# A change to a kernel

A Trainium2 kernel in Tile. Each change is traced through the code before it is run; then its result is given, and at the end why.

## The inputs

From the reference program:

~~~python
D_MODEL = 1024
BATCH = 1
SEQ = 128
DEPTH = 2
DEC_BATCH = 1
DEC_SEQ = 512
PAST_LEN = 128
GRID_W = 64
EPS = 1e-6
MLA_HEADS = 8
MLA_NOPE = 64
MLA_ROPE = 32
MLA_QK = MLA_NOPE + MLA_ROPE
MLA_V = 64
MLA_Q_RANK = 384
MLA_KV_RANK = 256
MLA_WIDTH = MLA_HEADS * MLA_V
ROPE_THETA = 10000.0
ATTN_BLOCK = 128
GDN_HEADS = 4
GDN_DK = 128
GDN_DV = 128
GDN_KW = GDN_HEADS * GDN_DK
GDN_VW = GDN_HEADS * GDN_DV
GDN_CHUNK = 64
CONV_W = 5
CM_GROUPS = 4
CM_CHUNK = 128
CM_WIDTH = 512
CM_GW = CM_WIDTH // CM_GROUPS
N_BRANCH = 3
BRANCH_W = 512
SPLIT_SIZES = (MLA_Q_RANK, MLA_KV_RANK, MLA_ROPE, MLA_WIDTH,
               2 * GDN_KW + GDN_VW, 2 * GDN_HEADS, 2 * GDN_HEADS, GDN_VW,
               CM_WIDTH, CM_WIDTH, CM_WIDTH, N_BRANCH * D_MODEL)
D_IN = sum(SPLIT_SIZES)
kernel_name = "hybrid_mla_gdn_chunkmlp_prefix_diffusion_step"
~~~

The reference program's inputs, by name, type and shape:

~~~text
x_prompt: float32 [1, 128, 1024]
x_sample: float32 [1, 512, 1024]
cache_ckv: float32 [1, 2, 128, 256]
cache_krope: float32 [1, 2, 128, 32]
state_gdn: float32 [1, 2, 2, 4, 128, 128]
c: float32 [1, 1024]
c_ctx: float32 [1024]
norm_g: float32 [2, 1024]
w_mod: float32 [2, 1024, 3072]
b_mod: float32 [2, 3072]
w_in: float32 [2, 1024, 7856]
q_a_norm: float32 [2, 384]
w_uq: float32 [2, 384, 768]
kv_a_norm: float32 [2, 256]
w_ukv: float32 [2, 256, 1024]
q_norm: float32 [2, 96]
k_norm: float32 [2, 96]
conv_w: float32 [2, 5, 1536]
a_log: float32 [2, 2, 4]
dt_bias: float32 [2, 2, 4]
gdn_onorm: float32 [2, 128]
cm_ln_g: float32 [2, 512]
cm_ln_b: float32 [2, 512]
w_s: float32 [2, 4, 128, 128]
b_s: float32 [2, 4, 128]
w_branch: float32 [2, 3, 512, 1024]
w_o: float32 [2, 1024, 1024]
~~~

## The kernel

This version passes the check below. Parts that the changes do not touch are left out, as marked.

~~~python
from contextlib import ExitStack
import concourse.bass as bass
import concourse.tile as tile
from concourse import mybir
from concourse._compat import with_exitstack
F32 = mybir.dt.float32
F32R = mybir.dt.float32r
I32 = mybir.dt.int32
AF = mybir.ActivationFunctionType
ALU = mybir.AluOpType
AX = mybir.AxisListType
PSUM = bass.MemoryType.PSUM
P = 128
NT = 640
NL = 512
HF = 320
KM = 8
DEPTH = 2
NB = {"G": 12, "V": 3, "qkv": 6, "C": 5, "D": 8, "ld": 1, "th": 4, "iv": 7, "Q": 8, "R": 12, "raw": 3, "hi": 4, "lo": 4}
EPS = 1e-6
HP = 100000
QK_SCALE = 96.0 ** -0.5
GELU_C = 0.7978845608028654
GELU_A = 0.044715
B_CQ, B_CKV, B_ZA, B_QKV, B_ZB, B_CU, B_CV, B_ZC, B_GL = 0, 3, 5, 9, 21, 25, 29, 33, 37
BLOCK_COLS = (
# ... lines 27 to 39 left out
def trunk_kernel(ctx: ExitStack, tc: tile.TileContext, a, o, depth=DEPTH, dump=None):
    nc = tc.nc
    V, S, G, PE = nc.vector, nc.scalar, nc.gpsimd, nc.tensor
    const = ctx.enter_context(tc.tile_pool(name="const", bufs=1))
    lay = ctx.enter_context(tc.tile_pool(name="lay", bufs=2))
    sb = ctx.enter_context(tc.tile_pool(name="sb", bufs=2))
    ps = ctx.enter_context(tc.tile_pool(name="ps", bufs=2, space=PSUM))
    uid = [0]
    def T(shape, tag, dt=F32, bufs=None, pool=None):
        uid[0] += 1
        kw = {} if bufs is None else {"bufs": bufs}
        return (pool or sb).tile(shape, dt, tag=tag, name=f"{tag}_{uid[0]}", **kw)
    def pdense():
        return T([P, 512], "dn", pool=ps, bufs=2)
    def p1():
        return T([P, 512], "mm", pool=ps, bufs=2)
    def p2():
        return T([P, 1024], "p2", pool=ps, bufs=2)
    def X(tag, shape, dt=F32):
        return T(shape, tag, dt, bufs=NB[tag])
    def rsqrt(v, y, w):
        V.tensor_scalar(w.bitcast(I32), v.bitcast(I32), 1, None, ALU.logical_shift_right)
        V.tensor_scalar(y.bitcast(I32), w.bitcast(I32), -1.0, float(0x5F3759DF), ALU.mult, ALU.add)
        for _ in range(3):
            V.tensor_tensor(w, v, y, ALU.mult)
            V.scalar_tensor_tensor(w, w, -0.5, y, ALU.mult, ALU.mult)
            V.scalar_tensor_tensor(y, w, 1.5, y, ALU.add, ALU.mult)
        return y
    def R(shape):
        return X("R", shape)
    def dbg(name, t):
        if dump and name in dump:
            nc.sync.dma_start(dump[name], t)
    def cload(name, shape):
        t = T(shape, "c_" + name, pool=const)
        nc.sync.dma_start(t, a[name])
        return t
    cc = cload("cc", [P, KM, 2])
    sel = cload("sel", [P, 2])
    ident = cload("ident", [P, P])
    dram = ctx.enter_context(tc.tile_pool(name="dram", bufs=1, space=bass.MemoryType.DRAM))
    xt = [None] * KM
    xsrc = [a["xT"][:, k, :] for k in range(KM)]
    masks = T([P, 5, P], "c_masks", pool=const)
    LE, GE, GT, LT, ONE = range(5)
    m01 = T([P, 2], "c_m01", pool=const)
    i16 = T([P, 16], "c_i16", pool=const)
    msk16 = T([P, 2, 32], "c_msk16", pool=const)
    cos = T([P, 6, 32], "c_cos", pool=const)
    sin = T([P, 6, 32], "c_sin", pool=const)
    avg = T([P, P], "c_avg", pool=const)
    V.memset(avg, 1.0 / 1024.0)
    s32 = T([P, KM, 32], "c_s32", pool=const)
    V.memset(s32, 0.0)
    cth = T([P, KM, 2], "c_cth", pool=const)
    S.activation(cth, cc, AF.Tanh, scale=0.5)
    V.scalar_tensor_tensor(cth, cth, 1.0, cc, ALU.add, ALU.mult)
    V.tensor_scalar(s32[:, :, 0:2], cth, 0.5, None, ALU.mult)
    def wload(src):
        w = X("raw", [P, 512])
        nc.sync.dma_start(w[:, 0 : src.shape[1]], src)
        return w
    def split_w(w, hi, lo):
        S.copy(hi, w)
        V.tensor_tensor(lo, w, hi, ALU.subtract)
    def wsplit(src, m=P):
        n = src.shape[1]
        w, hi, lo = wload(src), X("hi", [P, 512], F32R), X("lo", [P, 512], F32R)
        with tc.high_priority(HP):
            split_w(w[:, 0:n], hi[:, 0:n], lo[:, 0:n])
        return [(hi[:, c : c + m], lo[:, c : c + m]) for c in range(0, n, m)]
    def mm3(out, ah, al, bh, bl, start, stop):
        PE.matmul(out, ah, bh, start=start, stop=False)
        PE.matmul(out, ah, bl, start=False, stop=False)
        PE.matmul(out, al, bh, start=False, stop=stop)
    def dense(wk, xh, xl, evac, m=P):
        for hf in range(2):
            acc = pdense()
            cs = slice(hf * HF, hf * HF + HF)
            for k, (wh, wl) in enumerate(wk):
                mm3(acc[0:m, 0:HF], wh, wl, xh[k][:, cs], xl[k][:, cs], k == 0, k == len(wk) - 1)
            with tc.high_priority(HP):
                evac(acc[0:m, 0:HF], hf * HF, hf * HF + HF)
    def make_mod(l):
        bm = T([P, 24], "bmod", pool=lay)
        nc.sync.dma_start(bm, a["b_mod"][l])
        ng = T([P, KM], "normg", pool=lay)
        nc.sync.dma_start(ng, a["norm_g"][l])
        mod = T([P, 24, 2], "mod", pool=lay)
        for n in (0, 2, 1, 3, 4, 5):
            acc = pdense()
            for k in range(KM):
                w = wload(a["w_mod"][l, k, :, 512 * n : 512 * n + 512])
                q = 32 * (k % 4)
                PE.matmul(acc[q : q + 32, 0:512], s32[:, k, :], w, start=(k < 4), stop=(k >= 4), tile_position=(0, q))
            rows = X("ld", [P, 512])
            S.copy(rows, acc)
            pm = pdense()
            for j in range(4):
                PE.matmul(pm[:, 2 * j : 2 * j + 2], rows[:, j * P : (j + 1) * P], sel, start=True, stop=True)
            V.tensor_tensor(mod[:, 4 * n : 4 * n + 4, :], pm[:, 0:8].rearrange("p (a b) -> p a b", b=2),
                            bm[:, 4 * n : 4 * n + 4].unsqueeze(2).broadcast_to([P, 4, 2]), ALU.add)
        sc = T([P, KM, 2], "scale", pool=lay)
        V.scalar_tensor_tensor(sc, mod[:, 8:16, :], 1.0, ng.unsqueeze(2).broadcast_to([P, KM, 2]), ALU.add, ALU.mult)
        gate = T([P, KM, 2], "gate", pool=lay)
        V.tensor_scalar(gate, mod[:, 16:24, :], 0.25, None, ALU.mult)
        return mod, sc, gate
    STREAMS = ((0, NL, 0), (NL, NT, 1))
    def make_norm_sum():
        return p2()
    def norm_add(pn, k):
        sq = X("C", [P, NT])
        S.activation(sq, xt[k], AF.Square)
        for hf in range(2):
            PE.matmul(pn[:, 512 * hf : 512 * hf + HF], avg, sq[:, hf * HF : hf * HF + HF], start=(k == 0), stop=(k == KM - 1))
    def make_h(pn, mod, sc):
        rstd, var, scr = X("qkv", [P, 2, HF]), X("qkv", [P, 2, HF]), X("qkv", [P, 2, HF])
        V.tensor_scalar(var, pn.rearrange("p (a b) -> p a b", b=512)[:, :, 0:HF], EPS, None, ALU.add)
        rsqrt(var, rstd, scr)
        rs = rstd.rearrange("p a b -> p (a b)")
        hh, hl = [], []
        for k in range(KM):
            n = X("qkv", [P, NT])
            V.tensor_tensor(n, xt[k], rs, ALU.mult)
            hi = T([P, NT], f"hh{k}", F32R, bufs=1)
            full = X("qkv", [P, NT])
            for c0, c1, s in STREAMS:
                V.tensor_scalar(full[:, c0:c1], n[:, c0:c1], sc[:, k, s : s + 1], mod[:, k, s : s + 1], ALU.mult, ALU.add)
            S.copy(hi, full)
            lo = T([P, NT], f"hl{k}", F32R, bufs=1)
            V.tensor_tensor(lo, full, hi, ALU.subtract)
            hh.append(hi)
            hl.append(lo)
        return hh, hl
    def tanh2(psrc, tag="th"):
        t = X("th", [P, HF])
        S.activation(t, psrc, AF.Tanh, scale=0.5)
        return t
    def split2(f):
        hi = X("D", [P, NT], F32R)
        S.copy(hi, f)
        lo = X("D", [P, NT], F32R)
        V.tensor_tensor(lo, f, hi, ALU.subtract)
        return hi, lo
    def spill(t):
        uid[0] += 1
        d_ = dram.tile([P, NT], F32, tag=f"sp{uid[0]}", name=f"sp{uid[0]}")
        nc.sync.dma_start(d_, t)
        return d_
    def layer(l, mod, sc, gate, hh, hl, mid):
        K = Kern()
        def lvec(name, shape, src=None):
            t = T(shape, "l_" + name, pool=lay)
            nc.sync.dma_start(t, a[name][l] if src is None else src)
            return t
        def win(b, evac):
            dense(wsplit(a["w_in"][l, b, 0]) + wsplit(a["w_in"][l, b, 1]), hh, hl, evac)
# ... lines 197 to 214 left out
        S.activation(ya, ya, AF.Exp, scale=-1.0)
# ... lines 216 to 221 left out
        acc = T([P, 5, 8], "g_acc", bufs=1)
# ... lines 223 to 239 left out
        E = T([P, 5, 5, 8], "g_E", bufs=1)
# ... lines 241 to 247 left out
        def conv_block(j, outs):
# ... lines 249 to 251 left out
            G.memset(buf[:, 646:648], 0.0)
            def evac(acc, c0, c1):
                if c0 == 0:
                    S.copy(buf[:, 2:322], acc)
                else:
                    S.copy(buf[:, 322:514], acc[:, 0:192])
                    S.copy(buf[:, 518:646], acc[:, 192:320])
# ... lines 259 to 268 left out
        def qkv_head(h):
            out = []
            for j in (h, 4 + h, 8 + h):
                t = X("qkv", [P, 5, P])
                conv_block(j, (t[:, 0:4, :], t[:, 4, :]))
                out.append(t)
            return out
        def gdn_head(h, qT, kT, vT):
            Dm = []
            for d in range(2):
                gx = X("G", [P, 5, P])
                mk = masks[:, (LE, GE)[d], :].unsqueeze(1).broadcast_to([P, 5, P])
                V.tensor_tensor(gx, mk, g[:, :, 4 * d + h : 4 * d + h + 1].broadcast_to([P, 5, P]), ALU.mult)
                pd = p2()
                gf = gx.rearrange("p a b -> p (a b)")
                PE.matmul(pd[:, 0:512], masks[:, (GT, LT)[d], :], gf[:, 0:512], start=True, stop=True)
                PE.matmul(pd[:, 512:640], masks[:, (GT, LT)[d], :], gf[:, 512:640], start=True, stop=True)
                D = X("G", [P, 5, P])
                S.activation(D.rearrange("p a b -> p (a b)"), pd[:, 0:640], AF.Exp)
                V.tensor_tensor(D, D, mk, ALU.mult)
                Dm.append(D)
            junk = T([P, P], "junk", bufs=1)
            ssq = T([P, 2, 5], "ssq", bufs=2)
            for w, src in ((0, qT), (1, kT)):
                pk = p2()
                for t in range(5):
                    PE.transpose(pk[:, t * P : (t + 1) * P], src[:, t, :], ident)
# ... lines 296 to 307 left out
            for d in range(2):
# ... lines 309 to 311 left out
                V.tensor_tensor(res[:, d, :], res[:, d, :], br_[:, d, :], ALU.mult)
            pv = p2()
            for t in range(5):
                PE.transpose(pv[:, t * P : (t + 1) * P], vT[:, t, :], ident)
            vt = X("G", [P, 5, P])
            V.tensor_tensor(vt, pv[:, 0:640].rearrange("p (a b) -> p a b", b=P), ir.unsqueeze(2).broadcast_to([P, 5, P]), ALU.mult)
            B = [X("G", [P, 5, P]), X("G", [P, 5, P])]
            at = Dm
            for t in range(5):
                pgm = p2()
                PE.matmul(pgm[:, 0:128], kT[:, t, :], qT[:, t, :], start=True, stop=True)
                PE.matmul(pgm[:, 128:256], kT[:, t, :], kT[:, t, :], start=True, stop=True)
                for d in range(2):
                    V.scalar_tensor_tensor(B[d][:, t, :], pgm[:, 128:256], br2[:, d, t : t + 1], Dm[d][:, t, :], ALU.mult, ALU.mult)
                    V.scalar_tensor_tensor(at[d][:, t, :], pgm[:, 0:128], rk[:, t : t + 1], Dm[d][:, t, :], ALU.mult, ALU.mult)
            Y = inverse(B)
            if h == 0:
                dbg(f"B{l}", B[0])
                dbg(f"Y{l}", Y[0])
                dbg(f"Yb{l}", Y[1])
            vn = [X("V", [P, 5, P]), X("V", [P, 5, P])]
            z = X("V", [P, 5, P])
            st = []
            for d in range(2):
                s0 = T([P, P], "Q", bufs=NB["Q"])
                nc.sync.dma_start(s0, a["state"][l, d, h])
                st.append(s0)
            zdone = [0] * 5
            def vnew(d, t, rp):
                pvn = p1()
                PE.matmul(pvn[:, 0:P], Y[d][:, t, :], rp, start=True, stop=True)
                S.activation(vn[d][:, t, :], pvn[:, 0:P], AF.Copy, scale=br_[:, d, t : t + 1])
                if t != (3, 0)[d]:
                    vs = T([P, P], "Q", bufs=NB["Q"])
                    V.tensor_scalar(vs, pvn[:, 0:P], res[:, d, t : t + 1], None, ALU.mult)
                    return vs
            def att_out(t, acc_z):
                po = p1()
                PE.matmul(po[:, 0:P], at[0][:, t, :], vn[0][:, t, :], start=True, stop=False)
                PE.matmul(po[:, 0:P], at[1][:, t, :], vn[1][:, t, :], start=False, stop=True)
                if acc_z:
                    V.tensor_tensor(z[:, t, :], po[:, 0:P], z[:, t, :], ALU.add)
                else:
                    V.tensor_copy(z[:, t, :], po[:, 0:P])
# ... lines 356 to 401 left out
            for t0, t1 in ((0, 4), (4, 5)):
                n = (t1 - t0) * P
                pz = p1()
                for t in range(t0, t1):
                    PE.transpose(pz[:, (t - t0) * P : (t - t0 + 1) * P], z[:, t, :], ident)
                S.activation(z[:, t0:t1, :].rearrange("p a b -> p (a b)"), pz[:, 0:n], AF.Copy, scale=onorm[:, 0:1])
            brB.append(spill(z.rearrange("p a b -> p (a b)")))
        def inverse(B):
            B32 = X("iv", [P, 10, 32])
            for q in range(4):
                qs = slice(32 * q, 32 * q + 32)
                S.copy(B32[qs, 0:5], B[0][qs, :, qs])
                V.tensor_copy(B32[qs, 5:10], B[1][qs, :, qs])
            B16 = X("iv", [P, 10, 16])
            V.tensor_scalar(B16, B32[:, :, 0:16], m01[:, 0:1], None, ALU.mult)
            V.scalar_tensor_tensor(B16[:, 0:5], B32[:, 0:5, 16:32], m01[:, 1:2], B16[:, 0:5], ALU.mult, ALU.add)
            V.scalar_tensor_tensor(B16[:, 5:10], B32[:, 5:10, 16:32], m01[:, 1:2], B16[:, 5:10], ALU.mult, ALU.add)
            Y16 = X("iv", [P, 10, 16])
            V.tensor_copy(Y16[:, 0:5], i16.unsqueeze(1).broadcast_to([P, 5, 16]))
            V.tensor_copy(Y16[:, 5:10], i16[:, 15::-1].unsqueeze(1).broadcast_to([P, 5, 16]))
            for s in range(15):
                n = 15 - s
                sh = X("iv", [P, 10, 16])
                V.stream_shuffle(sh[:, 0:5, 0:n], B16[:, 0:5, s + 1 : 16], [16 * (j // 16) + s for j in range(32)])
                mir = B16[:, 5:10, 14 - s :: -1] if True else None
                V.stream_shuffle(sh[:, 5:10, 0:n], mir, [16 * (j // 16) + 15 - s for j in range(32)])
                V.tensor_tensor(sh[:, :, 0:n], sh[:, :, 0:n], Y16[:, :, s : s + 1].broadcast_to([P, 10, n]), ALU.mult)
                V.tensor_tensor(Y16[:, :, s + 1 : 16], Y16[:, :, s + 1 : 16], sh[:, :, 0:n], ALU.subtract)
            Ya = X("iv", [P, 10, 32])
            for c in range(2):
                cs = slice(16 * c, 16 * c + 16)
                V.tensor_scalar(Ya[:, 0:5, cs], Y16[:, 0:5], m01[:, c : c + 1], None, ALU.mult)
                V.tensor_scalar(Ya[:, 5:10, cs], Y16[:, 5:10, 15::-1], m01[:, c : c + 1], None, ALU.mult)
            YaT = X("iv", [P, 10, 32])
            V.transpose(YaT, Ya)
            Bm = X("iv", [P, 10, 32])
            for d in range(2):
                V.tensor_tensor(Bm[:, 5 * d : 5 * d + 5], B32[:, 5 * d : 5 * d + 5], msk16[:, d, :].unsqueeze(1).broadcast_to([P, 5, 32]), ALU.mult)
            pa = p2()
            for u in range(10):
                for q in range(4):
                    qs = slice(32 * q, 32 * q + 32)
                    PE.matmul(pa[qs, 32 * u : 32 * u + 32], Bm[qs, u, :], YaT[qs, u, :], start=True, stop=True, tile_position=(32 * q, 32 * q))
            t1 = X("iv", [P, 10, 32])
            S.copy(t1, pa[:, 0:320].rearrange("p (a b) -> p a b", b=32))
            pb = p2()
            for u in range(10):
                for q in range(4):
                    qs = slice(32 * q, 32 * q + 32)
                    PE.matmul(pb[qs, 32 * u : 32 * u + 32], t1[qs, u, :], Ya[qs, u, :], start=True, stop=True, tile_position=(32 * q, 32 * q))
            Y2 = X("iv", [P, 10, 32])
            V.tensor_tensor(Y2, Ya, pb[:, 0:320].rearrange("p (a b) -> p a b", b=32), ALU.subtract)
            Y2T = X("iv", [P, 10, 32])
            V.transpose(Y2T, Y2)
            Y = [X("G", [P, 5, P]), X("G", [P, 5, P])]
            for d in range(2):
                G.memset(Y[d], 0.0)
            YT = X("iv", [P, 5, 64])
            G.memset(YT, 0.0)
            for q in range(4):
                qs = slice(32 * q, 32 * q + 32)
# ... lines 463 to 468 left out
            for t in range(5):
                for b in range(2):
                    a0, a1 = 64 * b, 64 * b + 32
                    s0, s1 = slice(a0, a0 + 32), slice(a1, a1 + 32)
                    cs = slice(32 * t, 32 * t + 32)
                    PE.matmul(pc[s1, cs], B[0][s0, t, s1], Y2T[s0, t, :], start=True, stop=True, tile_position=(a0, a1))
                    PE.matmul(pc[s0, cs], B[1][s1, t, s0], Y2T[s1, 5 + t, :], start=True, stop=True, tile_position=(a1, a0))
            t2 = X("iv", [P, 5, 32])
            S.copy(t2, pc[:, 0:160].rearrange("p (a b) -> p a b", b=32))
            pd = p2()
            for t in range(5):
                for b in range(2):
# ... lines 481 to 491 left out
            for b in range(2):
                s0, s1 = slice(64 * b, 64 * b + 32), slice(64 * b + 32, 64 * b + 64)
                V.tensor_scalar(Y[0][s0, :, s1], v3(pd, s0), -1.0, None, ALU.mult)
                V.tensor_scalar(Y[1][s1, :, s0], v3(pd, s1), -1.0, None, ALU.mult)
            S.mul(YT[32:64, :, 0:32], v3(pe, slice(32, 64)), -1.0)
            S.mul(YT[64:96, :, 32:64], v3(pe, slice(64, 96)), -1.0)
            lo_, up_ = slice(0, 64), slice(64, 128)
            pf = p2()
            for t in range(5):
                cs = slice(64 * t, 64 * t + 64)
                PE.matmul(pf[up_, cs], B[0][lo_, t, up_], YT[lo_, t, :], start=True, stop=True, tile_position=(0, 64))
                PE.matmul(pf[lo_, cs], B[1][up_, t, lo_], YT[up_, t, :], start=True, stop=True, tile_position=(64, 0))
            t3 = X("iv", [P, 5, 64])
            S.copy(t3, pf[:, 0:320].rearrange("p (a b) -> p a b", b=64))
            pg_ = p2()
            for t in range(5):
                cs = slice(64 * t, 64 * t + 64)
# ... lines 509 to 513 left out
        def silu_block(b, tag):
            zt = X(tag, [P, NT])
            def evac(acc, c0, c1):
                th = tanh2(acc)
                V.scalar_tensor_tensor(zt[:, c0:c1], th, 1.0, acc, ALU.add, ALU.mult)
            win(b, evac)
            return zt
        def gelu_block(b, tag):
            gt_ = T([P, NT], tag, bufs=1)
            def evac(acc, c0, c1):
                q_ = X("th", [P, HF])
                S.activation(q_, acc, AF.Square)
                V.scalar_tensor_tensor(q_, q_, 1.0 / GELU_A, acc, ALU.add, ALU.mult)
                S.activation(q_, q_, AF.Tanh, scale=GELU_C * GELU_A)
                V.scalar_tensor_tensor(gt_[:, c0:c1], q_, 1.0, acc, ALU.add, ALU.mult)
            win(b, evac)
            return gt_
# ... lines 531 to 536 left out
        prs = pdense()
# ... lines 538 to 542 left out
        V.tensor_scalar(b2, b2, 0.5, None, ALU.mult)
        V.tensor_scalar(lngh, lng, 0.5, None, ALU.mult)
        heads = [qkv_head(0), qkv_head(1)]
        gdn_head(0, *heads[0])
        gv = [gelu_block(B_CV + q, f"ya{q}") for q in range(4)]
        heads.append(qkv_head(2))
        gdn_head(1, *heads[1])
        vnt = []
        mv = T([P, 5, 2], "mv", bufs=1)
        for t in range(5):
# ... lines 553 to 564 left out
        for t in range(5):
            V.tensor_scalar(vnt[t], vnt[t], mv[:, t, 0:1], lrs[:, t : t + 1], ALU.subtract, ALU.mult)
        cu = [gelu_block(B_CU + q, f"ya{4 + q}") for q in range(4)]
        heads.append(qkv_head(3))
        gdn_head(2, *heads[2])
        brC = []
        for q in range(4):
            zc = silu_block(B_ZC + q, "D")
            V.tensor_tensor(cu[q], cu[q], zc, ALU.mult)
            for t0, t1 in ((0, 4), (4, 5)):
# ... lines 575 to 579 left out
                V.scalar_tensor_tensor(sv[:, 0:n, :], psv[:, 0 : n * P].rearrange("p (a b) -> p a b", b=P), lngh[:, q : q + 1],
                                       b2[:, q, :].unsqueeze(1).broadcast_to([P, n, P]), ALU.mult, ALU.add)
                V.tensor_tensor(cu[q][:, cs], cu[q][:, cs], sv[:, 0:n, :].rearrange("p a b -> p (a b)"), ALU.mult)
            brC.append(cu[q])
        gdn_head(3, *heads[3])
        if mid is not None:
            mid()
        yacc = []
        def branch(n, brs):
            bh, bl = [], []
            for q, f in enumerate(brs):
                if n < 2:
                    u = X("ld", [P, NT])
                    nc.sync.dma_start(u, f)
                    f = silu_block((B_ZA, B_ZB)[n] + q, "C")
                    V.tensor_tensor(f, f, u, ALU.mult)
                hi, lo = split2(f)
                bh.append(hi)
                bl.append(lo)
            for m in range(KM):
                ga = {}
                def ev1(acc, c0, c1):
                    ga[c0] = X("th", [P, HF])
                    S.activation(ga[c0], acc, AF.Tanh, scale=0.5)
                win(B_GL + 8 * n + m, ev1)
                first = len(yacc) <= m
                if first:
                    yacc.append(T([P, NT], f"ya{m}", bufs=1))
                y = yacc[m]
                def ev2(acc, c0, c1):
                    if first:
                        V.scalar_tensor_tensor(y[:, c0:c1], ga[c0], 1.0, acc, ALU.add, ALU.mult)
                    else:
                        V.scalar_tensor_tensor(ga[c0], ga[c0], 1.0, acc, ALU.add, ALU.mult)
                        V.tensor_tensor(y[:, c0:c1], y[:, c0:c1], ga[c0], ALU.add)
                dense(wsplit(a["w_branch"][l, n, m]), bh, bl, ev2)
# ... lines 616 to 634 left out
        ones1 = masks[:, ONE, 0:1]
        def lowrank(b0, n, norm, tag):
            his, los, sqs = [], [], []
            for j in range(n):
# ... lines 639 to 643 left out
                sqs.append(sq)
                def evac(acc, c0, c1):
                    S.activation(hi[:, c0:c1], acc, AF.Copy, scale=norm[:, j : j + 1])
                    V.scalar_tensor_tensor(lo[:, c0:c1], acc, norm[:, j : j + 1], hi[:, c0:c1], ALU.mult, ALU.subtract)
                    S.activation(sq[:, c0:c1], acc, AF.Square)
                    if tag == "ckv" and c0:
                        S.copy(ckvc[:, j, :], acc[:, 192:320])
# ... lines 651 to 705 left out
        def awsplit(src, n):
            w, hi, lo = X("G", [P, 576]), X("G", [P, 576], F32R), X("G", [P, 576], F32R)
            nc.sync.dma_start(w[:, 0:n], src)
            split_w(w[:, 0:n], hi[:, 0:n], lo[:, 0:n])
            return hi, lo
        def attn_pair(hp):
# ... lines 712 to 803 left out
            for qt in range(4):
                qs = slice(qt * P, (qt + 1) * P)
                PT = []
# ... lines 807 to 843 left out
        for k in range(KM):
            hi_ = T([P, NT], f"hh{k}", F32R, bufs=1)
            S.copy(hi_, yacc[k])
            lo_ = T([P, NT], f"hl{k}", F32R, bufs=1)
            V.tensor_tensor(lo_, yacc[k], hi_, ALU.subtract)
            yh.append(hi_)
            yl.append(lo_)
        last = l == depth - 1
        pn = None if last else make_norm_sum()
        for m in range(KM):
            wk = wsplit(a["w_o"][l, m, 0]) + wsplit(a["w_o"][l, m, 1])
            xo = X("ld", [P, NT])
            nc.sync.dma_start(xo, xsrc[m])
            xn = T([P, NT], f"ya{m}", bufs=1)
            def evac(acc, c0, c1):
                cuts = ((0, c1, 0),) if c0 == 0 else ((c0, NL, 0), (NL, c1, 1))
                for b0, b1, s in cuts:
                    V.scalar_tensor_tensor(xn[:, b0:b1], acc[:, b0 - c0 : b1 - c0], gate[:, m, s : s + 1], xo[:, b0:b1], ALU.mult, ALU.add)
            dense(wk, yh, yl, evac)
            if last:
                nc.sync.dma_start(o["y"][:, m, :], xn)
            else:
                xt[m] = xn
                xsrc[m] = spill(xn)
                norm_add(pn, m)
        return pn
    mods = [make_mod(0)]
    for k in range(KM):
        xt[k] = T([P, NT], f"ya{k}", bufs=1)
        nc.sync.dma_start(xt[k], a["xT"][:, k, :])
    for name, t in (("masks", masks), ("m01", m01), ("i16", i16), ("msk16", msk16), ("cos", cos), ("sin", sin)):
        nc.sync.dma_start(t, a[name])
    pn = make_norm_sum()
    for k in range(KM):
        norm_add(pn, k)
    for l in range(depth):
        mod, sc, gate = mods[l]
        hh, hl = make_h(pn, mod, sc)
        mid = (lambda: mods.append(make_mod(l + 1))) if l + 1 < depth else None
        pn = layer(l, mod, sc, gate, hh, hl, mid)
def shape_constants(np):
    p = np.arange(128)
    f = lambda x: np.ascontiguousarray(x, dtype=np.float32)
    le = p[:, None] <= p[None, :]
    masks = np.stack([le, le.T, ~le, ~le.T, np.ones((128, 128), bool)], 1)
    masks[:, 2] = p[:, None] > p[None, :]
    masks[:, 3] = p[:, None] < p[None, :]
    low = (p % 32) < 16
    m01 = np.stack([low, ~low], 1)
    i16 = (p[:, None] % 16) == np.arange(16)[None, :]
    c32 = np.arange(32)
    msk16 = np.stack([low[:, None] & (c32 >= 16)[None, :], (~low)[:, None] & (c32 < 16)[None, :]], 1)
    sel = (p[:, None] % 32) == np.arange(2)[None, :]
    inv = np.float32(10000.0) ** (-np.arange(8, dtype=np.float32) / np.float32(8))
    tok = np.arange(512)
    ang = np.stack([(tok // 64).astype(np.float32)[:, None] * inv, (tok % 64).astype(np.float32)[:, None] * inv], 1)
    cs, sn = np.cos(ang), np.sin(ang)
    cos = np.stack([cs, cs], 2).reshape(4, 128, 32)
    sin = np.stack([-sn, sn], 2).reshape(4, 128, 32)
    cos = np.concatenate([cos, np.ones((2, 128, 32))], 0).transpose(1, 0, 2)
    sin = np.concatenate([sin, np.zeros((2, 128, 32))], 0).transpose(1, 0, 2)
    return {"ident": f(np.eye(128)), "masks": f(masks), "m01": f(m01), "i16": f(i16), "msk16": f(msk16),
            "sel": f(sel), "cos": f(cos), "sin": f(sin)}
def lay_out(np, x):
    f = np.ascontiguousarray
    L = DEPTH
    A = {k: np.asarray(v) for k, v in x.items()}
    d = shape_constants(np)
    toks = np.concatenate([A["x_sample"][0], A["x_prompt"][0]], 0)
    d["xT"] = f(toks.T.reshape(8, 128, 640).transpose(1, 0, 2))
    d["cc"] = f(np.stack([A["c"][0], A["c_ctx"]], 1).reshape(8, 128, 2).transpose(1, 0, 2))
    d["w_mod"] = f(A["w_mod"].reshape(L, 8, 128, 3072))
    d["b_mod"] = f(A["b_mod"].reshape(L, 24, 128).transpose(0, 2, 1))
    d["norm_g"] = f(A["norm_g"].reshape(L, 8, 128).transpose(0, 2, 1))
    w = A["w_in"]
    cols = np.concatenate([np.arange(s, s + 128) for s in BLOCK_COLS])
# ... lines 920 to 943 left out
OUTS = {"y": (128, 8, 640), "new_ckv": (2, 128, 256), "new_krope": (2, 128, 32), "new_state": (2, 2, 4, 128, 128)}
def kernel(**inputs):
# ... lines 946 to 950 left out
    a = {k: nc.dram_tensor(f"in_{k}", v.shape, mybir.dt.from_np(v.dtype), kind="ExternalInput").ap() for k, v in arrays.items()}
    o = {k: nc.dram_tensor(f"out_{k}", s, F32, kind="ExternalOutput").ap() for k, s in OUTS.items()}
# ... lines 953 to 964 left out
~~~

## The check

Each version is built for the chip and then run in the instruction-level simulator with its race detector on. The run must end, and the outputs must be finite and agree with the reference within bounds. A version can fail by a data race, a semaphore race, a deadlock, NaN or inf, wrong values, a read of memory that it has not written, or a refusal by the build. The simulator fills memory that was never written with NaN and refuses most reads of bytes that still belong to an earlier tile. Tile gives a tile its slot at its first write; tiles of one tag take their slots in the order in which the code first writes them, while other ready work may be reordered; a deadlock over slots is found when the kernel is built. The race detector takes semaphore waits and drains, with what follows from them, as order. Queue order serves between TensorE's matmuls and transposes, except in the row-tile case below; on another engine it does not order a compute instruction's write after an earlier compute instruction's read, whatever the distance. It also counts as data races, when nothing orders them, two engines on one PSUM bank and 32-partition quadrant, reads included; two matmuls from different row tiles of one tiling mode into one bank and quadrant; and two Pool instructions in which different Q7 cores both read or both write the same 16 partitions, the cores being counted from each operand's start partition. A wait on an engine's compute instruction covers its earlier compute instructions. Most reads of SBUF or PSUM bytes last written under another tensor's name are refused, padding included.

## Change 1, to the kernel above

~~~diff
--- before.py
+++ after.py
@@ -16,7 +16,7 @@
 HF = 320
 KM = 8
 DEPTH = 2
-NB = {"G": 12, "V": 3, "qkv": 6, "C": 5, "D": 8, "ld": 1, "th": 4, "iv": 7, "Q": 8, "R": 12, "raw": 3, "hi": 4, "lo": 4}
+NB = {"G": 13, "V": 3, "qkv": 6, "C": 5, "D": 8, "ld": 1, "th": 4, "iv": 7, "Q": 8, "R": 12, "raw": 3, "hi": 3, "lo": 3}
 EPS = 1e-6
 HP = 100000
 QK_SCALE = 96.0 ** -0.5
@@ -51,6 +51,8 @@
         return (pool or sb).tile(shape, dt, tag=tag, name=f"{tag}_{uid[0]}", **kw)
     def pdense():
         return T([P, 512], "dn", pool=ps, bufs=2)
+    def pnorm():
+        return T([P, 512], "p2", pool=ps, bufs=2)
     def p1():
         return T([P, 512], "mm", pool=ps, bufs=2)
     def p2():
@@ -87,8 +89,6 @@
     msk16 = T([P, 2, 32], "c_msk16", pool=const)
     cos = T([P, 6, 32], "c_cos", pool=const)
     sin = T([P, 6, 32], "c_sin", pool=const)
-    avg = T([P, P], "c_avg", pool=const)
-    V.memset(avg, 1.0 / 1024.0)
     s32 = T([P, KM, 32], "c_s32", pool=const)
     V.memset(s32, 0.0)
     cth = T([P, KM, 2], "c_cth", pool=const)
@@ -120,54 +120,56 @@
                 mm3(acc[0:m, 0:HF], wh, wl, xh[k][:, cs], xl[k][:, cs], k == 0, k == len(wk) - 1)
             with tc.high_priority(HP):
                 evac(acc[0:m, 0:HF], hf * HF, hf * HF + HF)
-    def make_mod(l):
-        bm = T([P, 24], "bmod", pool=lay)
-        nc.sync.dma_start(bm, a["b_mod"][l])
-        ng = T([P, KM], "normg", pool=lay)
-        nc.sync.dma_start(ng, a["norm_g"][l])
-        mod = T([P, 24, 2], "mod", pool=lay)
-        for n in (0, 2, 1, 3, 4, 5):
+    class Mod:
+        def __init__(self, l):
+            self.l = l
+            self.bm = T([P, 24], "bmod", pool=lay)
+            nc.sync.dma_start(self.bm, a["b_mod"][l])
+            self.ng = T([P, KM], "normg", pool=lay)
+            nc.sync.dma_start(self.ng, a["norm_g"][l])
+            self.raw = T([P, 24, 2], "mod", pool=lay)
+            self.sc = T([P, KM, 2], "scale", pool=lay)
+            self.gate = T([P, KM, 2], "gate", pool=lay)
+        def block(self, j, tag="raw"):
             acc = pdense()
-            for k in range(KM):
-                w = wload(a["w_mod"][l, k, :, 512 * n : 512 * n + 512])
-                q = 32 * (k % 4)
-                PE.matmul(acc[q : q + 32, 0:512], s32[:, k, :], w, start=(k < 4), stop=(k >= 4), tile_position=(0, q))
-            rows = X("ld", [P, 512])
-            S.copy(rows, acc)
+            for hf in range(2):
+                w = X(tag, [P, 4, P])
+                nc.sync.dma_start(w, a["w_mod"][self.l, j, hf])
+                for q in range(4):
+                    PE.matmul(acc[32 * q : 32 * q + 32, 0:P], s32[:, 4 * hf + q, :], w[:, q, :], start=(hf == 0), stop=(hf == 1), tile_position=(0, 32 * q))
+            rows = X("Q", [P, P])
+            S.copy(rows, acc[:, 0:P])
             pm = pdense()
-            for j in range(4):
-                PE.matmul(pm[:, 2 * j : 2 * j + 2], rows[:, j * P : (j + 1) * P], sel, start=True, stop=True)
-            V.tensor_tensor(mod[:, 4 * n : 4 * n + 4, :], pm[:, 0:8].rearrange("p (a b) -> p a b", b=2),
-                            bm[:, 4 * n : 4 * n + 4].unsqueeze(2).broadcast_to([P, 4, 2]), ALU.add)
-        sc = T([P, KM, 2], "scale", pool=lay)
-        V.scalar_tensor_tensor(sc, mod[:, 8:16, :], 1.0, ng.unsqueeze(2).broadcast_to([P, KM, 2]), ALU.add, ALU.mult)
-        gate = T([P, KM, 2], "gate", pool=lay)
-        V.tensor_scalar(gate, mod[:, 16:24, :], 0.25, None, ALU.mult)
-        return mod, sc, gate
+            PE.matmul(pm[:, 0:2], rows, sel, start=True, stop=True)
+            m = self.raw[:, j, :]
+            S.activation(m, pm[:, 0:2], AF.Identity, bias=self.bm[:, j : j + 1])
+            k = j % 8
+            if j // 8 == 1:
+                V.tensor_scalar(self.sc[:, k, :], m, 1.0, self.ng[:, k : k + 1], ALU.add, ALU.mult)
+            if j // 8 == 2:
+                V.tensor_scalar(self.gate[:, k, :], m, 0.25, None, ALU.mult)
     STREAMS = ((0, NL, 0), (NL, NT, 1))
-    def make_norm_sum():
-        return p2()
     def norm_add(pn, k):
         sq = X("C", [P, NT])
         S.activation(sq, xt[k], AF.Square)
-        for hf in range(2):
-            PE.matmul(pn[:, 512 * hf : 512 * hf + HF], avg, sq[:, hf * HF : hf * HF + HF], start=(k == 0), stop=(k == KM - 1))
-    def make_h(pn, mod, sc):
-        rstd, var, scr = X("qkv", [P, 2, HF]), X("qkv", [P, 2, HF]), X("qkv", [P, 2, HF])
-        V.tensor_scalar(var, pn.rearrange("p (a b) -> p a b", b=512)[:, :, 0:HF], EPS, None, ALU.add)
-        rsqrt(var, rstd, scr)
-        rs = rstd.rearrange("p a b -> p (a b)")
+        for t in range(5):
+            PE.matmul(pn[:, 8 * t : 8 * t + 1], sq[:, t * P : (t + 1) * P], masks[:, ONE, 0:1], start=(k == 0 and t == 0), stop=(k == KM - 1), skip_group_check=True)
+    def make_h(pn, md):
+        var, rstd = R([P, 5]), R([P, 5])
+        V.tensor_scalar(var, pn[:, 0:40].rearrange("p (a b) -> p a b", b=8)[:, :, 0], 1.0 / 1024, EPS, ALU.mult, ALU.add)
+        rsqrt(var, rstd, R([P, 5]))
+        prs = p2()
+        for t in range(5):
+            PE.matmul(prs[:, t * P : (t + 1) * P], rstd[:, t : t + 1].broadcast_to([P, P]), ident, start=True, stop=True)
         hh, hl = [], []
         for k in range(KM):
             n = X("qkv", [P, NT])
-            V.tensor_tensor(n, xt[k], rs, ALU.mult)
             hi = T([P, NT], f"hh{k}", F32R, bufs=1)
-            full = X("qkv", [P, NT])
+            lo = T([P, NT], f"hl{k}", F32R, bufs=1)
             for c0, c1, s in STREAMS:
-                V.tensor_scalar(full[:, c0:c1], n[:, c0:c1], sc[:, k, s : s + 1], mod[:, k, s : s + 1], ALU.mult, ALU.add)
-            S.copy(hi, full)
-            lo = T([P, NT], f"hl{k}", F32R, bufs=1)
-            V.tensor_tensor(lo, full, hi, ALU.subtract)
+                V.scalar_tensor_tensor(n[:, c0:c1], xt[k][:, c0:c1], md.sc[:, k, s : s + 1], prs[:, c0:c1], ALU.mult, ALU.mult)
+                S.activation(hi[:, c0:c1], n[:, c0:c1], AF.Identity, bias=md.raw[:, k, s : s + 1])
+                V.scalar_tensor_tensor(lo[:, c0:c1], n[:, c0:c1], md.raw[:, k, s : s + 1], hi[:, c0:c1], ALU.add, ALU.subtract)
             hh.append(hi)
             hl.append(lo)
         return hh, hl
@@ -186,7 +188,7 @@
         d_ = dram.tile([P, NT], F32, tag=f"sp{uid[0]}", name=f"sp{uid[0]}")
         nc.sync.dma_start(d_, t)
         return d_
-    def layer(l, mod, sc, gate, hh, hl, mid):
+    def layer(l, md, hh, hl, fill):
         K = Kern()
         def lvec(name, shape, src=None):
             t = T(shape, "l_" + name, pool=lay)
@@ -274,19 +276,17 @@
                 out.append(t)
             return out
         def gdn_head(h, qT, kT, vT):
-            Dm = []
+            gx = [X("G", [P, 5, P]), X("G", [P, 5, P])]
             for d in range(2):
-                gx = X("G", [P, 5, P])
-                mk = masks[:, (LE, GE)[d], :].unsqueeze(1).broadcast_to([P, 5, P])
-                V.tensor_tensor(gx, mk, g[:, :, 4 * d + h : 4 * d + h + 1].broadcast_to([P, 5, P]), ALU.mult)
-                pd = p2()
-                gf = gx.rearrange("p a b -> p (a b)")
-                PE.matmul(pd[:, 0:512], masks[:, (GT, LT)[d], :], gf[:, 0:512], start=True, stop=True)
-                PE.matmul(pd[:, 512:640], masks[:, (GT, LT)[d], :], gf[:, 512:640], start=True, stop=True)
-                D = X("G", [P, 5, P])
-                S.activation(D.rearrange("p a b -> p (a b)"), pd[:, 0:640], AF.Exp)
-                V.tensor_tensor(D, D, mk, ALU.mult)
-                Dm.append(D)
+                for t in range(5):
+                    S.activation(gx[d][:, t, :], masks[:, (LE, GE)[d], :], AF.Copy, scale=g[:, t, 4 * d + h : 4 * d + h + 1])
+            pd = p2()
+            for d in range(2):
+                gf = gx[d].rearrange("p a b -> p (a b)")
+                for c0, c1 in ((0, 512), (512, 640)):
+                    PE.matmul(pd[:, c0:c1], masks[:, (GT, LT)[d], :], gf[:, c0:c1], start=(d == 0), stop=(d == 1))
+            Bc = X("G", [P, 5, P])
+            S.activation(Bc.rearrange("p a b -> p (a b)"), pd[:, 0:640], AF.Exp)
             junk = T([P, P], "junk", bufs=1)
             ssq = T([P, 2, 5], "ssq", bufs=2)
             for w, src in ((0, qT), (1, kT)):
@@ -315,18 +315,22 @@
                 PE.transpose(pv[:, t * P : (t + 1) * P], vT[:, t, :], ident)
             vt = X("G", [P, 5, P])
             V.tensor_tensor(vt, pv[:, 0:640].rearrange("p (a b) -> p a b", b=P), ir.unsqueeze(2).broadcast_to([P, 5, P]), ALU.mult)
-            B = [X("G", [P, 5, P]), X("G", [P, 5, P])]
-            at = Dm
-            for t in range(5):
-                pgm = p2()
-                PE.matmul(pgm[:, 0:128], kT[:, t, :], qT[:, t, :], start=True, stop=True)
-                PE.matmul(pgm[:, 128:256], kT[:, t, :], kT[:, t, :], start=True, stop=True)
-                for d in range(2):
-                    V.scalar_tensor_tensor(B[d][:, t, :], pgm[:, 128:256], br2[:, d, t : t + 1], Dm[d][:, t, :], ALU.mult, ALU.mult)
-                    V.scalar_tensor_tensor(at[d][:, t, :], pgm[:, 0:128], rk[:, t : t + 1], Dm[d][:, t, :], ALU.mult, ALU.mult)
-            Y = inverse(B)
+            at = [X("G", [P, 5, P]), X("G", [P, 5, P])]
+            v5 = lambda p_: p_[:, 0:640].rearrange("p (a b) -> p a b", b=P)
+            pgq, pgk = p2(), p2()
+            for t in range(5):
+                PE.matmul(pgq[:, t * P : (t + 1) * P], kT[:, t, :], qT[:, t, :], start=True, stop=True)
+            for t in range(5):
+                PE.matmul(pgk[:, t * P : (t + 1) * P], kT[:, t, :], kT[:, t, :], start=True, stop=True)
+            V.tensor_tensor(at[1], v5(pgq), Bc, ALU.mult)
+            V.tensor_tensor(Bc, v5(pgk), Bc, ALU.mult)
+            for d in range(2):
+                V.tensor_tensor(at[d], at[1], masks[:, (LE, GE)[d], :].unsqueeze(1).broadcast_to([P, 5, P]), ALU.mult)
+            yield
+            Y = inverse(Bc, br2)
+            yield
             if h == 0:
-                dbg(f"B{l}", B[0])
+                dbg(f"B{l}", Bc)
                 dbg(f"Y{l}", Y[0])
                 dbg(f"Yb{l}", Y[1])
             vn = [X("V", [P, 5, P]), X("V", [P, 5, P])]
@@ -340,7 +344,7 @@
             def vnew(d, t, rp):
                 pvn = p1()
                 PE.matmul(pvn[:, 0:P], Y[d][:, t, :], rp, start=True, stop=True)
-                S.activation(vn[d][:, t, :], pvn[:, 0:P], AF.Copy, scale=br_[:, d, t : t + 1])
+                S.activation(vn[d][:, t, :], pvn[:, 0:P], AF.Copy, scale=br2[:, d, t : t + 1])
                 if t != (3, 0)[d]:
                     vs = T([P, P], "Q", bufs=NB["Q"])
                     V.tensor_scalar(vs, pvn[:, 0:P], res[:, d, t : t + 1], None, ALU.mult)
@@ -406,37 +410,40 @@
                     PE.transpose(pz[:, (t - t0) * P : (t - t0 + 1) * P], z[:, t, :], ident)
                 S.activation(z[:, t0:t1, :].rearrange("p a b -> p (a b)"), pz[:, 0:n], AF.Copy, scale=onorm[:, 0:1])
             brB.append(spill(z.rearrange("p a b -> p (a b)")))
-        def inverse(B):
-            B32 = X("iv", [P, 10, 32])
+        def inverse(B, br2):
+            u4 = lambda t_: t_.rearrange("p (d a) b -> p d a b", d=2)
+            Br = X("iv", [P, 5, 32])
             for q in range(4):
                 qs = slice(32 * q, 32 * q + 32)
-                S.copy(B32[qs, 0:5], B[0][qs, :, qs])
-                V.tensor_copy(B32[qs, 5:10], B[1][qs, :, qs])
-            B16 = X("iv", [P, 10, 16])
-            V.tensor_scalar(B16, B32[:, :, 0:16], m01[:, 0:1], None, ALU.mult)
-            V.scalar_tensor_tensor(B16[:, 0:5], B32[:, 0:5, 16:32], m01[:, 1:2], B16[:, 0:5], ALU.mult, ALU.add)
-            V.scalar_tensor_tensor(B16[:, 5:10], B32[:, 5:10, 16:32], m01[:, 1:2], B16[:, 5:10], ALU.mult, ALU.add)
+                S.copy(Br[qs], B[qs, :, qs])
+            B32 = X("iv", [P, 10, 32])
+            V.tensor_tensor(u4(B32), Br.unsqueeze(1).broadcast_to([P, 2, 5, 32]), br2.unsqueeze(3).broadcast_to([P, 2, 5, 32]), ALU.mult)
+            Bd = X("iv", [P, 10, 16])
+            V.tensor_scalar(Bd, B32[:, :, 0:16], m01[:, 0:1], None, ALU.mult)
+            V.scalar_tensor_tensor(Bd, B32[:, :, 16:32], m01[:, 1:2], Bd, ALU.mult, ALU.add)
+            MIR = [16 * (j // 16) + 15 - j % 16 for j in range(32)]
+            B16 = X("iv", [P, 5, 16])
+            V.stream_shuffle(B16, Bd[:, 5:10, 15::-1], MIR)
+            V.tensor_copy(Bd[:, 5:10], B16)
             Y16 = X("iv", [P, 10, 16])
-            V.tensor_copy(Y16[:, 0:5], i16.unsqueeze(1).broadcast_to([P, 5, 16]))
-            V.tensor_copy(Y16[:, 5:10], i16[:, 15::-1].unsqueeze(1).broadcast_to([P, 5, 16]))
+            S.copy(Y16, i16.unsqueeze(1).broadcast_to([P, 10, 16]))
             for s in range(15):
                 n = 15 - s
                 sh = X("iv", [P, 10, 16])
-                V.stream_shuffle(sh[:, 0:5, 0:n], B16[:, 0:5, s + 1 : 16], [16 * (j // 16) + s for j in range(32)])
-                mir = B16[:, 5:10, 14 - s :: -1] if True else None
-                V.stream_shuffle(sh[:, 5:10, 0:n], mir, [16 * (j // 16) + 15 - s for j in range(32)])
+                V.stream_shuffle(sh[:, :, 0:n], Bd[:, :, s + 1 : 16], [16 * (j // 16) + s for j in range(32)])
                 V.tensor_tensor(sh[:, :, 0:n], sh[:, :, 0:n], Y16[:, :, s : s + 1].broadcast_to([P, 10, n]), ALU.mult)
                 V.tensor_tensor(Y16[:, :, s + 1 : 16], Y16[:, :, s + 1 : 16], sh[:, :, 0:n], ALU.subtract)
+            Ym = X("iv", [P, 5, 16])
+            V.stream_shuffle(Ym, Y16[:, 5:10, 15::-1], MIR)
             Ya = X("iv", [P, 10, 32])
             for c in range(2):
                 cs = slice(16 * c, 16 * c + 16)
-                V.tensor_scalar(Ya[:, 0:5, cs], Y16[:, 0:5], m01[:, c : c + 1], None, ALU.mult)
-                V.tensor_scalar(Ya[:, 5:10, cs], Y16[:, 5:10, 15::-1], m01[:, c : c + 1], None, ALU.mult)
+                S.activation(Ya[:, 0:5, cs], Y16[:, 0:5], AF.Copy, scale=m01[:, c : c + 1])
+                V.tensor_scalar(Ya[:, 5:10, cs], Ym, m01[:, c : c + 1], None, ALU.mult)
             YaT = X("iv", [P, 10, 32])
             V.transpose(YaT, Ya)
             Bm = X("iv", [P, 10, 32])
-            for d in range(2):
-                V.tensor_tensor(Bm[:, 5 * d : 5 * d + 5], B32[:, 5 * d : 5 * d + 5], msk16[:, d, :].unsqueeze(1).broadcast_to([P, 5, 32]), ALU.mult)
+            V.tensor_tensor(u4(Bm), u4(B32), msk16.unsqueeze(2).broadcast_to([P, 2, 5, 32]), ALU.mult)
             pa = p2()
             for u in range(10):
                 for q in range(4):
@@ -453,6 +460,7 @@
             V.tensor_tensor(Y2, Ya, pb[:, 0:320].rearrange("p (a b) -> p a b", b=32), ALU.subtract)
             Y2T = X("iv", [P, 10, 32])
             V.transpose(Y2T, Y2)
+            V.tensor_tensor(u4(Y2T), u4(Y2T), br2.unsqueeze(3).broadcast_to([P, 2, 5, 32]), ALU.mult)
             Y = [X("G", [P, 5, P]), X("G", [P, 5, P])]
             for d in range(2):
                 G.memset(Y[d], 0.0)
@@ -471,8 +479,8 @@
                     a0, a1 = 64 * b, 64 * b + 32
                     s0, s1 = slice(a0, a0 + 32), slice(a1, a1 + 32)
                     cs = slice(32 * t, 32 * t + 32)
-                    PE.matmul(pc[s1, cs], B[0][s0, t, s1], Y2T[s0, t, :], start=True, stop=True, tile_position=(a0, a1))
-                    PE.matmul(pc[s0, cs], B[1][s1, t, s0], Y2T[s1, 5 + t, :], start=True, stop=True, tile_position=(a1, a0))
+                    PE.matmul(pc[s1, cs], B[s0, t, s1], Y2T[s0, t, :], start=True, stop=True, tile_position=(a0, a1))
+                    PE.matmul(pc[s0, cs], B[s1, t, s0], Y2T[s1, 5 + t, :], start=True, stop=True, tile_position=(a1, a0))
             t2 = X("iv", [P, 5, 32])
             S.copy(t2, pc[:, 0:160].rearrange("p (a b) -> p a b", b=32))
             pd = p2()
@@ -493,14 +501,14 @@
                 s0, s1 = slice(64 * b, 64 * b + 32), slice(64 * b + 32, 64 * b + 64)
                 V.tensor_scalar(Y[0][s0, :, s1], v3(pd, s0), -1.0, None, ALU.mult)
                 V.tensor_scalar(Y[1][s1, :, s0], v3(pd, s1), -1.0, None, ALU.mult)
-            S.mul(YT[32:64, :, 0:32], v3(pe, slice(32, 64)), -1.0)
-            S.mul(YT[64:96, :, 32:64], v3(pe, slice(64, 96)), -1.0)
+            for d, s0, c in ((0, slice(32, 64), 0), (1, slice(64, 96), 32)):
+                V.scalar_tensor_tensor(YT[s0, :, c : c + 32], v3(pe, s0), -1.0, br2[s0, d, :].unsqueeze(2).broadcast_to([32, 5, 32]), ALU.mult, ALU.mult)
             lo_, up_ = slice(0, 64), slice(64, 128)
             pf = p2()
             for t in range(5):
                 cs = slice(64 * t, 64 * t + 64)
-                PE.matmul(pf[up_, cs], B[0][lo_, t, up_], YT[lo_, t, :], start=True, stop=True, tile_position=(0, 64))
-                PE.matmul(pf[lo_, cs], B[1][up_, t, lo_], YT[up_, t, :], start=True, stop=True, tile_position=(64, 0))
+                PE.matmul(pf[up_, cs], B[lo_, t, up_], YT[lo_, t, :], start=True, stop=True, tile_position=(0, 64))
+                PE.matmul(pf[lo_, cs], B[up_, t, lo_], YT[up_, t, :], start=True, stop=True, tile_position=(64, 0))
             t3 = X("iv", [P, 5, 64])
             S.copy(t3, pf[:, 0:320].rearrange("p (a b) -> p a b", b=64))
             pg_ = p2()
@@ -543,10 +551,18 @@
         V.tensor_scalar(b2, b2, 0.5, None, ALU.mult)
         V.tensor_scalar(lngh, lng, 0.5, None, ALU.mult)
         heads = [qkv_head(0), qkv_head(1)]
-        gdn_head(0, *heads[0])
+        gd = [gdn_head(0, *heads[0])]
+        next(gd[0])
+        gd.append(gdn_head(1, *heads[1]))
+        next(gd[1])
+        next(gd[0])
+        next(gd[0], None)
         gv = [gelu_block(B_CV + q, f"ya{q}") for q in range(4)]
         heads.append(qkv_head(2))
-        gdn_head(1, *heads[1])
+        gd.append(gdn_head(2, *heads[2]))
+        next(gd[2])
+        next(gd[1])
+        next(gd[1], None)
         vnt = []
         mv = T([P, 5, 2], "mv", bufs=1)
         for t in range(5):
@@ -566,7 +582,10 @@
             V.tensor_scalar(vnt[t], vnt[t], mv[:, t, 0:1], lrs[:, t : t + 1], ALU.subtract, ALU.mult)
         cu = [gelu_block(B_CU + q, f"ya{4 + q}") for q in range(4)]
         heads.append(qkv_head(3))
-        gdn_head(2, *heads[2])
+        gd.append(gdn_head(3, *heads[3]))
+        next(gd[3])
+        next(gd[2])
+        next(gd[2], None)
         brC = []
         for q in range(4):
             zc = silu_block(B_ZC + q, "D")
@@ -581,9 +600,8 @@
                                        b2[:, q, :].unsqueeze(1).broadcast_to([P, n, P]), ALU.mult, ALU.add)
                 V.tensor_tensor(cu[q][:, cs], cu[q][:, cs], sv[:, 0:n, :].rearrange("p a b -> p (a b)"), ALU.mult)
             brC.append(cu[q])
-        gdn_head(3, *heads[3])
-        if mid is not None:
-            mid()
+        next(gd[3])
+        next(gd[3], None)
         yacc = []
         def branch(n, brs):
             bh, bl = [], []
@@ -601,6 +619,8 @@
                 def ev1(acc, c0, c1):
                     ga[c0] = X("th", [P, HF])
                     S.activation(ga[c0], acc, AF.Tanh, scale=0.5)
+                if fill:
+                    fill.pop(0)()
                 win(B_GL + 8 * n + m, ev1)
                 first = len(yacc) <= m
                 if first:
@@ -849,7 +869,7 @@
             yh.append(hi_)
             yl.append(lo_)
         last = l == depth - 1
-        pn = None if last else make_norm_sum()
+        pn = None if last else pnorm()
         for m in range(KM):
             wk = wsplit(a["w_o"][l, m, 0]) + wsplit(a["w_o"][l, m, 1])
             xo = X("ld", [P, NT])
@@ -858,7 +878,7 @@
             def evac(acc, c0, c1):
                 cuts = ((0, c1, 0),) if c0 == 0 else ((c0, NL, 0), (NL, c1, 1))
                 for b0, b1, s in cuts:
-                    V.scalar_tensor_tensor(xn[:, b0:b1], acc[:, b0 - c0 : b1 - c0], gate[:, m, s : s + 1], xo[:, b0:b1], ALU.mult, ALU.add)
+                    V.scalar_tensor_tensor(xn[:, b0:b1], acc[:, b0 - c0 : b1 - c0], md.gate[:, m, s : s + 1], xo[:, b0:b1], ALU.mult, ALU.add)
             dense(wk, yh, yl, evac)
             if last:
                 nc.sync.dma_start(o["y"][:, m, :], xn)
@@ -867,20 +887,25 @@
                 xsrc[m] = spill(xn)
                 norm_add(pn, m)
         return pn
-    mods = [make_mod(0)]
     for k in range(KM):
         xt[k] = T([P, NT], f"ya{k}", bufs=1)
         nc.sync.dma_start(xt[k], a["xT"][:, k, :])
     for name, t in (("masks", masks), ("m01", m01), ("i16", i16), ("msk16", msk16), ("cos", cos), ("sin", sin)):
         nc.sync.dma_start(t, a[name])
-    pn = make_norm_sum()
+    mods = [Mod(l) for l in range(depth)]
+    pn = pnorm()
     for k in range(KM):
         norm_add(pn, k)
+    for k in range(KM):
+        mods[0].block(k, "G")
+        mods[0].block(8 + k, "G")
     for l in range(depth):
-        mod, sc, gate = mods[l]
-        hh, hl = make_h(pn, mod, sc)
-        mid = (lambda: mods.append(make_mod(l + 1))) if l + 1 < depth else None
-        pn = layer(l, mod, sc, gate, hh, hl, mid)
+        hh, hl = make_h(pn, mods[l])
+        fill = [] if l else [lambda j=j: mods[0].block(j) for j in range(16, 24)]
+        if l + 1 < depth:
+            nxt = [lambda j=j: mods[l + 1].block(j) for j in range(24)]
+            fill = [(lambda f=nxt[3 * i : 3 * i + 3], g=g: [u() for u in [g] + f]) for i, g in enumerate(fill)]
+        pn = layer(l, mods[l], hh, hl, fill)
 def shape_constants(np):
     p = np.arange(128)
     f = lambda x: np.ascontiguousarray(x, dtype=np.float32)
@@ -912,7 +937,7 @@
     toks = np.concatenate([A["x_sample"][0], A["x_prompt"][0]], 0)
     d["xT"] = f(toks.T.reshape(8, 128, 640).transpose(1, 0, 2))
     d["cc"] = f(np.stack([A["c"][0], A["c_ctx"]], 1).reshape(8, 128, 2).transpose(1, 0, 2))
-    d["w_mod"] = f(A["w_mod"].reshape(L, 8, 128, 3072))
+    d["w_mod"] = f(A["w_mod"].reshape(L, 2, 4, 128, 24, 128).transpose(0, 4, 1, 3, 2, 5))
     d["b_mod"] = f(A["b_mod"].reshape(L, 24, 128).transpose(0, 2, 1))
     d["norm_g"] = f(A["norm_g"].reshape(L, 8, 128).transpose(0, 2, 1))
     w = A["w_in"]
~~~

### Trace

**Step 1, the hunks in order.**
- `NB`: G 12→13, hi/lo 4→3.
- `pnorm()`: a `[P, 512]` tile under tag "p2".
- `avg` and its memset go.
- `make_mod` becomes `Mod`, with `block(j)` per 128 columns. It uses "raw" or "G" weights, "Q" rows, two "dn" tiles, and slices of `raw`, `sc`, `gate`.
- `norm_add`: five one-column matmuls into `pn[:, 8t]`. `make_h`: `prs` in p2.
- `layer` takes `md` and `fill`.
- `gdn_head` becomes a generator with one `Bc`, batched `pgq`/`pgk`, and `br2` in `vnew`.
- `inverse(B, br2)`: one unscaled B, mirrored second direction, `br2` applied later.
- Calls are interleaved; `fill.pop(0)()` enters `branch`; the main loop and the `w_mod` layout change.

**Step 2, space.** G gains 640·4 = 2560 bytes per partition; hi and lo each lose 2048; `avg` loses 512. The net is −2048 bytes. PSUM is dn 2×1, mm 2×1 and p2 2×2 banks: 8, unchanged.

**Step 3, norm sum.** Does one `start` serve five columns? At k=0, t=0 the `start` clears the bits of the whole bank. At t=1, column 8 has a clear bit, so it overwrites. At k=1 every bit is set and it adds; k=7, t=4 is the last. The Trainium skill's PSUM page names this idiom for groups on disjoint columns. The reader takes `pn[:, 0:40]...[:, :, 0]`, which is columns 0, 8, ..., 32, all written. The `masks` DMA is issued before `norm_add`. The factor 1/1024 moves into the `tensor_scalar`.

**Step 4, make_h.** `prs[m, n]` = Σ rstd[k]·I[k, n] = rstd[n]; t=0..3 fill bank 0 and t=4 fills bank 1. Each `start` clears bits, never data. The stationary operand is a step-0 free-dim read; partitions still come from dim 0. Then n = x·sc·prs with a single PSUM input, hi = n+shift, lo = (n+shift)−hi, the same values as before. `pn` and `prs` take two p2 slots, and `pn` is released after `var`.

**Step 5, Mod layout.** The reshape (L,2,4,128,24,128) transposed gives [L,24,2,128,4,128], so `[l, j, hf]` is [128,4,128]. Row 512·hf+128·q+p pairs with `s32[:, 4*hf+q]`. Quadrant q gets hf=0 with start, then hf=1, always from row tile 0 at distinct column tiles, so the bank is not hit from different row tiles. `sel` sums p%32 over the quadrants, giving [P,2]. The bias is column j. j=8..15 writes `sc`, 16..23 writes `gate`.

**Step 6, who writes sc, raw and gate before use?** For layer 0, blocks 0..7 and 8..15 precede `make_h`. `fill` has eight entries for l=0: entry i runs `mods[0].block(16+i)` and blocks 3i..3i+2 of `mods[l + 1]`. Entry 0 does 0,1,2 and entry 7 does 21,22,23. One branch of eight m's empties it, before `w_o`. `l` is bound late, but the lambdas run inside `layer(0)`, so the index is 1. For l=1 `fill` is `[]`. Both sets of "lay" tiles fit bufs=2.

**Step 7, decay.** With d=0, pd[m,n] = Σ over m<k≤n of g, zero unless m<n. With d=1 it is the sum over n≤k<m, zero unless m>n. The supports are disjoint, so accumulation loses nothing; the diagonal gives exp(0)=1. Banks 0 and 1 each get their own start at d=0. Masking at the end restores `at`: `at[0]` is taken from `at[1]` before `at[1]` is masked in place.

**Step 8, rk leaves at.** The old sum was at·rk[j]·vn[j] with vn scaled by `br_`. The new vn is scaled by `br2`, which is equal if br2 = br_·rk. The line forming `br2` is left out; its old use as row scale on the raw kkᵀ, with `vt` scaled by `ir`, fits. `vs` uses `res`, still from `br_`, so the state path is unchanged in the printed lines.

**Step 9, inverse with B unmasked.** Does the wrong triangle leak? Elimination at s=0 reads columns 1..15 of row 0; at s=7 columns 8..15; at s=14 column 15 only. That is the upper part. The old d=1 read row 15−s, columns 14−s downward; after `MIR` and column reversal this is row s, columns s+1 upward. `Y16` starts as identity in both halves and `Ym` mirrors back. `msk16` cuts `Bm` to the right triangle. pc takes `B[s0, t, s1]` and `B[s1, t, s0]`; pf takes lo/up and up/lo. None includes the other direction.

**Step 10, scaling.** pc contracts over partition j, so `br2[j]` may sit on Y2T's rows, which is done before pc. The old B carried it in the same product. YT's off-diagonal parts are scaled from `pe` by `br2[s0, d]`. YT's diagonal copies and the operands of pd and pe lie in left-out lines; copies from Y2T would inherit the scale, as pf needs. Operands are one PSUM and one SBUF at equal starts, multiples of 32.

**Step 11, slots.** Head 0 at its first yield keeps Bc, vt and two `at`; its gx are dead. Head 1 adds four: eight. Inverse of head 0 adds two Y: ten. A token-major k tile per head, if the left-out lines hold one in G, makes twelve of 13. For heads 1/2 and 2/3 the count is the same. "qkv": heads 0 and 1 fill six, and `qkv_head(2)` comes after `gd[0]` has ended. "V" holds three in one head's last stage, and those stages do not overlap. In p2, `pgq` and `pgk` take both slots, and each is freed by a V op that reads Bc, whose pd is already read. "iv" is used by one inverse at a time; live tiles at Ya are B32, Y16, Ym, Ya, below seven.

**Step 12, R and hi/lo.** R has 12 slots; the printed lines form no excess. A `win` holds two hi and two lo; three leaves one spare, and the next second half waits only for an earlier dense. No printed use needs four at once.

**Step 13, order.** All new accesses are to Tile tiles, which carry tracked dependencies; `Bc` in place and `Y2T` in place are same-engine chains that get semaphores. No raw semaphore is added or lost. `brB` is still appended in order 0, 1, 2, 3.

**Step 14, weighing.** No printed line yields a fault. The riskiest new access is the unmasked `Bc` with `br2` applied late, closed by `V.tensor_tensor(u4(Y2T), u4(Y2T), br2...)` and the triangle-selecting slices. Residual risk lies in slot counts for R and G through left-out lines, as a deadlock. The forecast is a pass.

Verdict before the run: it passes the check (chance of passing: 77 in 100).

### Result

The version passed the check.

## Why change 1 passed

A near version deadlocked:

~~~text
DeadlockException: Deadlock detected!
Tile D_1583_7364 (needed by I-7365, InstTensorTensor from kernel.py::182) is waiting for a slot of tag 'D' of pool 'sb' (bufs=7); all of that tag's slots are held by D_1576_7350, D_1577_7352, D_1578_7354, D_1579_7356, D_1580_7358, D_1581_7360, D_1582_7362.
Tile ld_1726_8250 (needed by I-8251, InstDMACopy from kernel.py::611) is waiting for a slot of tag 'ld' of pool 'sb' (bufs=1); all of that tag's slots are held by ld_1712_8174.
Tile hi_1612_7536 (needed by I-7538, InstTensorCopy from kernel.py::103) is waiting for a slot of tag 'hi' of pool 'sb' (bufs=3); all of that tag's slots are held by hi_1596_7435, hi_1601_7469, hi_1604_7475.
[cut]
~~~

From that version to this one (the hunks that bear on the fault; 11 others are left out):

~~~diff
--- before.py
+++ after.py
@@ -17,5 +17,5 @@
 KM = 8
 DEPTH = 2
-NB = {'G': 14, 'V': 3, 'qkv': 6, 'C': 5, 'D': 7, 'ld': 1, 'th': 4, 'iv': 7, 'Q': 8, 'R': 12, 'raw': 3, 'hi': 3, 'lo': 3}
+NB = {"G": 13, "V": 3, "qkv": 6, "C": 5, "D": 8, "ld": 1, "th": 4, "iv": 7, "Q": 8, "R": 12, "raw": 3, "hi": 3, "lo": 3}
 EPS = 1e-6
 HP = 100000
~~~

It could most easily have broken in slot counts, and tag D has no spare. In `branch`, each `split2(f)` takes two D tiles. With four blocks in `brs`, `bh` and `bl` hold 4 × 2 = 8, and `dense(wsplit(a["w_branch"][l, n, m]), bh, bl, ev2)` reads all eight for every m. `"D": 8` covers that exactly.

The near version sets `'D': 7` and `'G': 14`. Its message says D_1583_7364 waits while D_1576_7350 to D_1582_7362 hold all seven slots. The eighth tile, the last `lo`, never gets a slot. The seven holders wait for dense products that also need the eighth. The uids run consecutively, so the branch is likely n = 2; for n < 2, `ld` and `silu_block` tiles would come between. The `ld` and `hi` waits likely follow from this stall: `"ld": 1`, `"hi": 3` and `"lo": 3` also stand in the passing version.

The deciding rule comes from the code and the message: a tile keeps its slot until its last access, here its last reader. The printed hunk also changes G from 14 to 13, and 11 other hunks are not shown, but the D count alone explains the message; no run isolates it. Tile found this while building, so there was no program. The kernel before the change also had `"D": 8`.

The trace in hindsight. The forecast was right. Steps 11 and 12, the slot counts, carried it, but tag D was never counted, though it is full at eight of eight. Step 14 places the risk in "slot counts for R and G", while the near version failed on D.

False: step 13, "All new accesses are to Tile tiles": `block` also reads `a["w_mod"][self.l, j, hf]`, a DRAM input.

The pass settles the R and G doubts and the three `hi`/`lo` slots for the build. Step 8 (the formation of `br2`), step 10 (YT's diagonal) and step 11 (the k tile in G) rested on left-out lines or a guess; the pass shows only that the values agree. The chip: not run.

To carry over. When a change trades slots between tags in the `NB` table, count for every tag the tiles held until one common reader, here two per `split2` times four blocks, including tags whose value looks unchanged.
